# A change to a kernel

A Trainium2 kernel in raw Bass. Each change is traced through the code before it is run; then its result is given, and at the end why.

## The inputs

From the reference program:

~~~python
D_MODEL = 1024
BATCH = 1
SEQ = 512
DEPTH = 1
DEC_BATCH = 8
DEC_SEQ = 1
PAST_LEN = 512
PAGE_SIZE = 128
D_MIX = D_MODEL
H_A = 6
DK_A = 64
DV_A = 64
CHUNK_A = 64
H_B = 6
DK_B = 32
DV_B = 64
H_C = 4
DH_C = 64
DILATED_PAIRS = ((128, 1), (512, 4), (2048, 16))
QB_C = 128
QB_B = 128
N_GROUPS = 4
EXPERTS_PER_GROUP = 4
N_EXPERTS = N_GROUPS * EXPERTS_PER_GROUP
TOP_K_IN_GROUP = 2
D_FF_E = 512
PLE_DIM = 256
RMS_EPS = 1e-6
MASK_VALUE = -1e30
COL_SIZES = (H_A * DK_A, H_A * DK_A, H_A * DV_A, H_A * DV_A,
             H_B * 2 * DK_B, H_B * 2 * DK_B, H_B * DV_B,
             H_C * DH_C, H_C * DH_C, H_C * DH_C,
             H_C * DH_C, H_C * DH_C, H_C * DH_C,
             H_C * DH_C, H_C * DH_C, H_C * DH_C)
N_IN = 2 * H_A * DK_A + 2 * H_A * DV_A + 2 * H_B * 2 * DK_B + H_B * DV_B + 3 * len(DILATED_PAIRS) * H_C * DH_C
kernel_name = 'hybrid_hgrn2_diffattn_dilated_hmoe_step'
~~~

The reference program's inputs, by name, type and shape:

~~~text
x_prompt: float32 [1, 512, 1024]
x_sample: float32 [8, 1, 1024]
state_hgrn: float32 [1, 8, 6, 64, 64]
cache_k_diff: float32 [1, 40, 128, 6, 2, 32]
cache_v_diff: float32 [1, 40, 128, 6, 64]
cache_win128: float32 [1, 8, 128, 2, 4, 64]
cache_win512: float32 [1, 8, 512, 2, 4, 64]
cache_win2048: float32 [1, 8, 512, 2, 4, 64]
page_table: int32 [8, 4]
p_prompt: float32 [1, 1, 512, 256]
p_sample: float32 [1, 8, 1, 256]
norm_mix: float32 [1, 1024]
w_in: float32 [1, 1024, 4992]
hgrn_lb_logits: float32 [1, 384]
hgrn_norm: float32 [1, 64]
diff_lambda: float32 [1, 4, 32]
diff_norm: float32 [1, 64]
w_out: float32 [1, 1024, 1024]
norm_ffn: float32 [1, 1024]
router_group_w: float32 [1, 1024, 4]
router_group_b: float32 [1, 4]
router_expert_w: float32 [1, 1024, 16]
router_expert_b: float32 [1, 16]
moe_w_gate: float32 [1, 16, 1024, 512]
moe_w_up: float32 [1, 16, 1024, 512]
moe_w_down: float32 [1, 16, 512, 1024]
norm_ple: float32 [1, 1024]
ple_w_gate: float32 [1, 1024, 1024]
ple_w_proj: float32 [1, 256, 1024]
norm_final: float32 [1024]
~~~

## The kernel

This version passes the check below. Parts that the changes do not touch are left out, as marked.

~~~python
import numpy as np
import concourse.bass as bass
from concourse import mybir
from contextlib import ExitStack
F32 = mybir.dt.float32
BF16 = mybir.dt.bfloat16
I32 = mybir.dt.int32
U8 = mybir.dt.uint8
ALU = mybir.AluOpType
ACT = mybir.ActivationFunctionType
AX = mybir.AxisListType
P = 128
D = 1024
DC = D // P
SEQ = 512
NT = SEQ // P
NS = 8
NTOK = SEQ + NS
# ... lines 19 to 26 left out
NG = 3
WIN = (128, 512, 512)
DIL = (1, 4, 16)
NEG = -1e30
EPS = 1e-6
NGRP = 4
EPG = 4
NE = 16
FF = 512
FC = FF // P
PLE = 256
PC = PLE // P
MAXT = NE + (2 * NTOK - NE) // P
CAPW = FF * DC * 2 + D * FC
BIG = 1e30
SCALE_A = 64 ** -0.5
SCALE_B = 32 ** -0.5
SCALE_C = 64 ** -0.5
LAM_INIT = 0.8 - 0.6
LEVELS = 7
BIGT = 1e9
LN_SPLIT = 2.0 ** -63
C_COL = 7 * SLAB
def tile_rows(i):
    return P if i < NT else NS
PART = 2
PE_STEPS = ("lev_mm", "kt", "h_out", "h_state", "dst_v", "dst_o")
H_SHARE = 1.6
D_SHARE = 1.7
NEW_FILL = 4
ORDER = (0, 1, 2, 4, 5, 6, 7, 9, 11, 8, 10, 12, 3)
Q_LAG, Q_EVERY = 11, 5
C_PACE = dict(dec_wt=3, dec_v=2)
KR_EARLY = 4
RO_EVERY = 10
def projection_units():
    units = []
    for s in ORDER:
        col = s * SLAB
        if s < 7:
            kinds = ("FM", "FM", "TM", "TM", "FM", "FM", "TM")[s]
            if kinds == "FM":
                units += [("FM", s, c * P, P, (s, c)) for c in range(3)]
            else:
                units += [("TM", s, 0, SLAB, (s, i)) for i in range(NT)]
        else:
            g, half = divmod(col - C_COL, 768)
            if half == 0:
                units += [("FM", s, c * P, P, (7 + g, c)) for c in range(3)]
            else:
                units += [("FM", s, 0, P, (7 + g, 3))]
                units += [("TM", s, P, 2 * P, (7 + g, i)) for i in range(NT)]
        units.append(("SM", s, 0, SLAB, None))
        units[-1], units[-2] = units[-2], units[-1]
    out = []
    for n, un in enumerate(units):
        out.append(un)
        if n and units[n - 1][0] == "SM":
            out.append(("SS", units[n - 1][1], 0, SLAB, None))
    if out[-1][0] == "SM":
        out.append(("SS", out[-1][1], 0, SLAB, None))
    return out
def unit_marks(units):
    last = {sl: max(u for u in range(len(units)) if units[u][1] == sl and units[u][0] != "SS") for sl in range(NSLAB)}
    summed = {units[u][1]: u for u in range(len(units)) if units[u][0] == "SS"}
    return last, summed
def dilated_units():
    out = [("res", x, c) for x in range(NT) for c in range(2)]
    return out + [("band", x, c) for x in range(NT) for c in range(2)]
def unit_keys(n):
    kind, x, _ = dilated_units()[n]
    return 2 if kind == "res" or x else 1
def schedule(units):
    last, summed = unit_marks(units)
    steps, todo = [], [(u, c, c + PART) for u, un in enumerate(units) for c in ((0,) if un[0] == "SS" else range(0, DC, PART))]
    def project_one():
        u, c0, c1 = todo.pop(0)
        steps.append(("proj", u, c0, c1))
        at = ORDER.index(units[u][1])
        if u == last[units[u][1]] and c1 == DC and at + 2 < NSLAB:
            steps.append(("slab", at + 2))
            if at < 8:
                steps.extend([("copy", 1 + x, at) for x in range(2)])
            elif at < 10:
# ... lines 111 to 114 left out
    def weave(seq, share):
        owed = 0
        for st in seq:
            steps.append(st)
# ... lines 119 to 125 left out
    steps.append(("samp_t",))
    project(last[1] + 2)
    steps.append(("act_fn",))
    project(last[1] + 4)
    steps.append(("log_f",))
    project(max(last[2], summed[2]))
    steps.append(("state_in",))
    h = []
    nlev = NT * LEVELS
    j = 0
    h += [("lev_d", 0), ("lev_e", 0)]
    for i in range(NT):
        h += [("io_a", i), ("lev_mm", i, 0), ("io_b", i)]
        for l in range(1, LEVELS + 1):
            j = i * LEVELS + l - 1
            if j + 1 < nlev:
                h += [("lev_d", j + 1), ("lev_e", j + 1)]
            h += [("lev_q", j), ("lev_cp", i, l - 1), ("lev_mm", i, l)]
            if l == 3:
                h.append(("kt", i))
        h += [("lev_cp", i, LEVELS), ("h_out", i), ("h_state", i)]
    weave(h, H_SHARE)
    weave([("dst_v", b) for b in range(NS)] + [("dst_new",)], 0.3)
    for _ in range(NEW_FILL):
        project_one()
    steps.append(("dst_o",))
    steps.append(("state_out",))
    project(last[6])
    nd = NT * HB
    d = []
    for n in range(nd + 2):
        if n < nd:
            d.append(("d_s", n))
        if 1 <= n <= nd:
            d.append(("d_t", n - 1))
        if n >= 2:
# ... lines 162 to 174 stand in the diff
    keys, at_q = [("dec_q", b) for b in range(NS)], None
    fresh = True
    stop = len(units)
    owed = 0
    for k, st in enumerate(d):
        steps.append(st)
        owed += D_SHARE
        while todo and todo[0][0] < stop and owed >= 1:
            project_one()
            owed -= 1
        if at_q is None and todo[0][0] > summed[11]:
            at_q = k + Q_LAG
            steps += [("q_out",), ("cached", 0, 0), ("cached", 1, 0)]
        if at_q is not None and keys and k >= at_q:
            b = keys[0][1]
            steps.append(keys.pop(0))
            steps.append(("cached", b + 2, 0) if b + 2 < NS else ("cached", b + 2 - NS, 1))
            at_q = k + Q_EVERY
        if fresh and (not todo or todo[0][0] > summed[12]):
            fresh = False
            steps.append(("dec_new",))
    project(stop - 1)
    for _, b in keys:
        steps += [("dec_q", b), ("cached", b + 2, 0) if b + 2 < NS else ("cached", b + 2 - NS, 1)]
    if fresh:
        steps.append(("dec_new",))
    free, ro, n_ro, owed, open_ = 0, 0, 0, 0, True
    for k, st in enumerate(c):
        steps.append(st)
        if todo:
            project_one()
# ... lines 206 to 210 left out
        if not todo and k == ro:
            steps.append(("gate_mul",))
        if not todo and k > ro and (k - ro) % RO_EVERY == 2 and (k - ro) // RO_EVERY < NT:
            steps.append(("ro", (k - ro) // RO_EVERY))
            n_ro += 1
        if side and not todo and k >= free:
            steps.append(side.pop(0))
            kind = steps[-1]
            if kind[0] == "dec_v" and kind[1] % 2 and kind[1] // 2 + 2 < NS:
                steps.append(("cached", kind[1] // 2 + 2, 1))
            free = k + C_PACE.get(kind[0], 1)
    for kind in side:
        steps.append(kind)
        if kind[0] == "dec_v" and kind[1] % 2 and kind[1] // 2 + 2 < NS:
            steps.append(("cached", kind[1] // 2 + 2, 1))
    steps.append(("dec_out",))
    steps += [("ro", i) for i in range(n_ro, NT)]
    late = [("krows", u) for u in range(KR_EARLY, n_kr)]
    for i in range(NT):
        steps += [("mt", i)] + late[:1]
        late = late[1:]
        if i == 0:
            steps.append(("dec_join",))
    return steps + late + [("dec_sum",), ("ro", NT)]
def key_row_units():
    out = []
    for i in range(NT):
        out.append((i, (1, 2)))
    return out + [(i, None) for i in range(NT)] + [(NT - 1, (0,))]
def hybrid_kernel(nc, a, o):
    ctx = ExitStack()
    with ctx:
# ... lines 243 to 252 left out
        cF = EXPERT[:, at0:at0 + 12 * SEQ].rearrange("p (g q t) -> p g q t", g=NG, q=4)
        at0 += 12 * SEQ
# ... lines 255 to 267 left out
        S = EXPERT[:, at0:at0 + SLAB].rearrange("p (c n) -> p c n", c=3)
# ... lines 269 to 277 left out
        XM = sb("XM", [P, NT + 1, D])
# ... lines 279 to 283 left out
        dF_ = sb("dF", [P, 6 * SEQ])
# ... lines 285 to 287 left out
        wk = sb("wk", [P, 2, 3 * SEQ])
        work, work2 = wk[:, 0], wk[:, 1]
        PT = sb("PT", [P, 2, SEQ])
        ident = sb("ident", [P, P])
        ones = sb("ones", [P, P])
        identb = sb("identb", [P, P], BF16)
        mband = sb("mband", [P, 2 * P], BF16)
# ... lines 295 to 303 left out
        ps = ctx.enter_context(nc.psum_tensor("ps", [P, 8, 512], F32))
# ... lines 305 to 321 left out
        part = [kdil[0].rearrange("p g n -> p (g n)")[:, 0:SLAB], work[:, 2 * SEQ:2 * SEQ + SLAB]]
# ... lines 323 to 326 left out
        st0 = 2 * DC * SLAB + 12 * SEQ + 2 * NT * SLAB + (NT + 1) * SLAB + NT * NG * 256
        qrep = [aF_[:, k0:k0 + NQ], EXPERT[:, st0:st0 + NQ]]
        SC = aF_[:, k0 + NQ:k0 + NQ + 96].rearrange("p (g r) -> p g r", g=NG)
        SD = EXPERT[:, 2 * DC * SLAB + 12 * SEQ + 1152:2 * DC * SLAB + 12 * SEQ + 1536].rearrange("p (j r) -> p j r", j=PAGES)
# ... lines 331 to 337 left out
        kst = [[wk[:, k, 2 * SEQ:3 * SEQ] for k in range(2)], [EXPERT[:, z1 + k * SLAB:z1 + (k + 1) * SLAB] for k in range(2)]]
# ... lines 339 to 343 left out
        ds = EXPERT[:, 2 * DC * SLAB + 12 * SEQ:2 * DC * SLAB + 12 * SEQ + NT * SLAB]
# ... lines 345 to 362 left out
        names = """act_seq dve_seq pool_seq cload nload consts rstd_ok xn_ok xt_pe xt_ok gain_pe gain_ok unit_pe unit_ok outs
            tab_ok row_in row_exp samp_t_pe samp_t_ok prep_e prep_f prep_ln prep_ok
            lev_d lev_e lev_q lev_pe lev_cp io_d io_e io_ok kt_pe kt_ok h_out_pe h_out_ok h_st_pe h_st_ok
            d_s_pe d_max d_exp d_a d_t_pe d_t_ok d_o_pe d_o_ok c_s_pe c_max c_exp c_t_pe c_t_ok c_o_pe c_o_ok res_ok res_st res_ld mg_d mg_e
# ... lines 367 to 372 left out
        S_ = {n: sem(n) for n in names}
# ... lines 374 to 389 left out
        wflat = wk[:].rearrange("p a n -> p (a n)")
# ... lines 391 to 420 left out
        before = take(4, 4)
        place = [take(4) for _ in range(2)]
# ... lines 423 to 425 left out
        eq = [take(T5 * 5, 4) for _ in range(2)]
# ... lines 427 to 429 left out
        gm, gs, gw, e2, w1, w2 = (take(T5) for _ in range(6))
        t4 = take(T5, 4)
        m12, ek, rk, xk, qk, tk, mk = (take(2 * T5) for _ in range(7))
        q4 = take(2 * T5, 4)
        n4 = take(NE, 4)
        nx, incl, exc = (take(NE) for _ in range(3))
# ... lines 436 to 443 left out
        idxc = [take(1, dt=I32) for _ in range(2)]
# ... lines 445 to 454 left out
        plp_, prow, pTt = [], [], []
        for base, n_rows in ((z0, PP_EARLY), (CAPW + DC * FF, T5 - PP_EARLY)):
            plp_.append(EXPERT[:, base:base + PC * D].rearrange("p (c n) -> p c n", c=PC))
            base += PC * D
            prow += [EXPERT[:, base + k * PLE:base + (k + 1) * PLE] for k in range(n_rows)]
            base += n_rows * PLE
            pTt.append([EXPERT[:, base + k * PLE:base + (k + 1) * PLE].rearrange("p (c t) -> p c t", c=PC) for k in range(2)])
        assert base + 2 * PLE <= CAPW + 2 * DC * FF
        SEQ_P = (0, NT, 1, 2, 3)
        PG_AT = {(0, 0): 1, (0, 1): 2, (2, 0): 3, (1, 1): 4, (2, 1): 5, (3, 0): 6, (3, 1): 7, (4, 0): 8, (4, 1): 9}
        junk = wflat[:, 2 * D:3 * D]
        xflat = xT[:].rearrange("p c t -> p (c t)")
        pproj = [xflat[:, k * D:(k + 1) * D] for k in range(NT)] + [samp_[:, N_IN - D:N_IN]]
        assert off[0] <= N_IN - D
        ybuf = [[aflat[:, k * D:(k + 1) * D] for k in range(2)], [aflat[:, (2 + k) * D:(3 + k) * D] for k in range(2)]]
        UNITS = projection_units()
        NU = len(UNITS)
        LASTU, SUMU = unit_marks(UNITS)
        STEPS = schedule(UNITS)
        H_END = STEPS.index(("state_out",))
        LATER = {UNITS[st[1]][1] for st in STEPS[H_END:] if st[0] == "proj" and UNITS[st[1]][0] == "SM" and st[2] == 0}
        PART0_LAST = max(SUMU[sl] for sl in range(NSLAB) if sl not in LATER)
        CU = dilated_units()
        NCU = len(CU)
        xflat0 = xT[:].rearrange("p c t -> p (c t)")
        CW = 256 + 2 * HC
        assert NT * CW <= DC * NTOK - NS * SLAB
        resid = xflat0[:, 0:NT * CW].rearrange("p (r n) -> p r n", r=NT)
        res_d = dram("res_d", [SEQ, CW])
        resn = fst[:, 0:32].rearrange("p (i n) -> p i n", i=NT)
        bst = fst[:, 32:64].rearrange("p (i n) -> p i n", i=NT)
# ... lines 486 to 491 stand in the diff
        KR_ALL = [16 * sum(KR_DMAS[k::2]) for k in range(2)]
        KR_FIRST = [16 * sum(KR_DMAS[k:KR_EARLY:2]) for k in range(2)]
        WO_AT = {(0, 0): 1, (0, 1): 2, (1, 0): 3, (1, 1): 4, (2, 0): 5, (NT, 0): 6, (2, 1): 7, (3, 0): 8, (3, 1): 9}
        WO_ALL = 9
        KPER = 2 * PAGES // 2 + NG
        Q_STORES = 16 * 10
        block = ctx.enter_context(nc.Block())
        def f2(ap, n):
            return ap.unsqueeze(2).to_broadcast([ap.shape[0], ap.shape[1], n])
        def rows_of(buf, i):
            return buf[:, :, i * P:(i + 1) * P]
        @block.sync
        def _(sp):
            for i in range(NT + 1):
                src = a["x_prompt"][0, i * P:(i + 1) * P, :] if i < NT else a["x_sample"].rearrange("b t d -> (b t) d")
                sp.dma_start(XM[0:tile_rows(i), i, :], src).then_inc(xload[i], 16)
            w = a["w_in"][0].rearrange("(c p) n -> p c n", p=P)
            wins = [a["cache_win128"], a["cache_win512"], a["cache_win2048"]]
            outs = [0]
            def out(dst, src):
                outs[0] += 1
                sp.dma_start(dst, src).then_inc(S_["outs"], 16)
            def load_slab(at):
                if at >= 2:
                    sp.wait_ge(S_["unit_pe"], 1 + LASTU[ORDER[at - 2]])
                sl = ORDER[at]
                sp.dma_start(slab[at % 2], w[:, :, sl * SLAB:(sl + 1) * SLAB]).then_inc(slabload[at % 2], 16)
            def copy(g, b):
                n = WIN[g] - 1
                out(o["win_sample"][g][0, b, 0:n].rearrange("r k h d -> (r k h d)").rearrange("(a n) -> a n", a=16),
                    wins[g][0, b, 1:n + 1].rearrange("r k h d -> (r k h d)").rearrange("(a n) -> a n", a=16))
# ... lines 523 to 546 left out
            def cached(b, kv):
# ... lines 548 to 550 left out
                elif kv == 1 and b < 2:
                    sp.wait_ge(S_["kused"], NS - 1 + b)
                elif kv == 1:
# ... lines 554 to 567 left out
            def outputs():
# ... lines 569 to 576 left out
                for i in range(NT):
                    out(o["v_diff_prompt"][0, 0, i * P:(i + 1) * P].rearrange("t h d -> t (h d)"), bvT[:, i])
                    for g in range(NG):
                        lo = i * P - (SEQ - WIN[g])
# ... lines 581 to 652 left out
        def _(pool):
# ... lines 654 to 661 left out
            seq(g.memset(identb[:], 0.0))
            seq(g.memset(ident[:], 0.0))
            g.affine_select(out=identb[:], in_=identb[:], compare_op=ALU.not_equal, fill=1.0, base=0,
                            pattern=[[-1, P]], channel_multiplier=1).then_inc(S_["consts"], 1)
            g.affine_select(out=ident[:], in_=ident[:], compare_op=ALU.not_equal, fill=1.0, base=0,
# ... lines 667 to 673 left out
            seq(g.memset(mband[:], 0.0))
            seq(g.affine_select(out=mband[:, 0:P], in_=mband[:, 0:P], compare_op=ALU.is_ge, fill=NEG, base=0,
                                pattern=[[1, P]], channel_multiplier=-1))
            g.affine_select(out=mband[:, P:2 * P], in_=mband[:, P:2 * P], compare_op=ALU.is_ge, fill=NEG, base=0,
# ... lines 678 to 698 left out
            def krows(u):
# ... lines 700 to 706 left out
                for k, g in enumerate(groups):
                    lo = i * P - (SEQ - WIN[g])
# ... lines 709 to 711 left out
            def c_pv(n):
# ... lines 713 to 721 left out
            does = dict(krows=krows, c_pv=c_pv)
# ... lines 723 to 762 left out
        def _(act):
# ... lines 764 to 774 left out
            for i in range(NT + 1):
# ... lines 776 to 779 left out
                s.activation(rstd[0:r, i:i + 1], ssq[0:r, i:i + 1], ACT.Exp, scale=-0.5).then_inc(S_["rstd_ok"], 1)
# ... lines 781 to 789 left out
            s.activation(lb, lb, ACT.Exp).then_inc(S_["row_exp"], 1)
            act.wait_ge(S_["row_in"], 3)
            s.activation(tmp[:, 0:2], tmp[:, 0:2], ACT.Exp).then_inc(S_["row_exp"], 1)
            def proj(u, k0, k1):
# ... lines 794 to 805 left out
                elif kind == "SS":
                    src, dst = src[0:NS, 0:SLAB], samp[:, sl * SLAB:(sl + 1) * SLAB]
                elif kind == "TM":
# ... lines 809 to 811 left out
                else:
                    g, c = at
                    if g < 2:
                        dst = aF[:, g, c, 0:SEQ]
                    elif g < 7:
# ... lines 817 to 822 left out
            def samp_t():
                act.wait_ge(S_["samp_t_pe"], 1)
                s.activation(aF[:, 0:2, :, SEQ:NTOK].rearrange("p a c t -> p (a c) t"),
# ... lines 826 to 833 left out
            def log_f():
                s.preload_act_table_set("natural_log")
                for c in range(3):
                    act.wait_ge(S_["prep_f"], c + 1)
                    fb = wk[:].rearrange("p a n -> p (a n)")[:, c * NTOK:(c + 1) * NTOK]
# ... lines 839 to 845 left out
            def lev_e(j):
# ... lines 847 to 849 left out
                s.activation(Dv[:, :, 1], Dv[:, :, 1], ACT.Exp)
                s.activation(Dv[:, :, 0], Dv[:, :, 0], ACT.Exp, scale=-1.0).then_inc(S_["lev_e"], 1)
            def io_a(i):
# ... lines 853 to 855 left out
                s.activation(work2[:, 768:1152].rearrange("p (c t) -> p c t", c=3), rows_of(bF, i), ACT.Exp)
                s.activation(work2[:, 1152:1536], work2[:, 1152:1536], ACT.Exp, scale=-1.0).then_inc(S_["io_e"], 1)
# ... lines 858 to 865 left out
                s.activation(XM[:, i, 0:SLAB].rearrange("p (c e v) -> p c e v", c=3, e=2),
                             ps[:, 6, 0:SLAB].rearrange("p (c e v) -> p c e v", c=3, e=2),
                             ACT.Copy).then_inc(S_["h_out_ok"], 1)
            def d_s(n):
                act.wait_ge(S_["d_max"], n + 1)
                if n == 0:
                    act.wait_ge(S_["s_new"], 1)
                K = (n // HB + 1) * P
                if n >= 2:
                    act.wait_ge(S_["d_t_pe"], n - 1)
                for m in range(2):
                    last = s.activation(wk[:, n % 2, m * SEQ:m * SEQ + K], ps[:, 2 + 2 * (n % 2) + m, 0:K], ACT.Exp,
                                        bias=negm[:, 2 * (n % 2) + m:2 * (n % 2) + m + 1],
                                        accum_out=den[:, 2 * (n % 2) + m:2 * (n % 2) + m + 1])
                last.then_inc(S_["d_exp"], 1)
            def d_t(n):
                K = (n // HB + 1) * P
                act.wait_ge(S_["d_t_pe"], n + 1)
                if n >= 2:
                    act.wait_ge(S_["d_o_pe"], n - 1)
                s.activation(PT[:, n % 2, 0:K], ps[:, 6, 0:K], ACT.Copy).then_inc(S_["d_t_ok"], 1)
            def d_pv(n):
                i, h = divmod(n, HB)
                if h == HB - 1:
                    act.wait_ge(S_["d_o_pe"], n + 1)
                    s.activation(XM[:, i, SLAB:2 * SLAB], ps[:, 7, 0:SLAB], ACT.Copy).then_inc(S_["d_o_ok"], 1)
            def stats(n):
                kind, x, c = CU[n]
                if kind == "res":
                    return resid[:, x, 256 + 2 * c:258 + 2 * c], resid[:, x, 260 + 2 * c:262 + 2 * c]
                return bst[:, x, 2 * c:2 * c + 2], bst[:, x, HC + 2 * c:HC + 2 * c + 2]
# ... lines 897 to 909 stand in the diff
                N = 2 * unit_keys(n) * P
                act.wait_ge(S_["c_t_pe"], n + 1)
                if n >= 2:
                    act.wait_ge(S_["c_o_pe"], n - 1)
                else:
                    act.wait_ge(S_["d_o_pe"], NT * HB)
                s.activation(PT[:, n % 2, 0:N], ps[:, 6, 0:N], ACT.Copy).then_inc(S_["c_t_ok"], 1)
            def c_pv(n):
                kind, x, c = CU[n]
                if kind == "res" and c == 1:
                    act.wait_ge(S_["c_o_pe"], n + 1)
                    s.activation(resid[:, x, 0:256], ps[:, 7, 0:256],
                                 ACT.Copy).then_inc(S_["res_ok"], 1)
                if kind == "band" and c == 1:
                    act.wait_ge(S_["mg_d"], x + 1)
                    g_ = mgw[x % 2]
                    s.activation(g_[:, 0:2 * HC], g_[:, 0:2 * HC], ACT.Exp).then_inc(S_["mg_e"], 1)
            def krows(u):
                i, groups = KU[u]
                act.wait_ge(S_["kr_pe"], u + 1)
                if u >= 2:
                    act.wait_ge(kr_out[u % 2], 16 * sum(KR_DMAS[u % 2:u:2]))
                if u == KR_EARLY:
                    act.wait_ge(S_["ot_pe"], 2)
                stage = kst[u >= KR_EARLY][u % 2]
                w = SLAB if groups is None else 256 * len(groups)
                s.activation(stage[:, 0:w], ps[:, u % 2, 0:w], ACT.Copy).then_inc(S_["kr_ok"], 1)
            def dec_soft():
                act.wait_ge(S_["row_ok"], 1)
                s.activation(RD, RD, ACT.Exp, bias=st96[:, 0:1], accum_out=st96[:, 1:2])
                s.activation(RC, RC, ACT.Exp, bias=st32[:, 0:1], accum_out=st32[:, 1:2]).then_inc(S_["row_exp"], 1)
# ... lines 941 to 944 left out
            def dst_v(b):
                if b == 0:
                    act.wait_ge(S_["h_st_ok"], NT)
                    act.wait_ge(S_["h_out_pe"], NT)
                    s.activation(fex, bF[:, :, SEQ:NTOK], ACT.Exp).then_inc(S_["row_exp"], 1)
            def ro(i):
# ... lines 951 to 953 left out
                s.activation(q, q, ACT.Exp, scale=-0.5).then_inc(S_["ro_e"], 1)
# ... lines 955 to 960 left out
            does = dict(proj=proj, samp_t=samp_t, act_fn=act_fn, log_f=log_f, gate_fn=gate_fn, lev_e=lev_e, io_a=io_a, kt=kt, h_out=h_out, d_s=d_s,
                        d_t=d_t, d_pv=d_pv, c_s=c_s, c_t=c_t, c_pv=c_pv, krows=krows, dec_soft=dec_soft, dst_v=dst_v,
# ... lines 963 to 967 left out
            def inv_rms(i, sem_name):
# ... lines 969 to 972 left out
                s.activation(rstd[0:r, i:i + 1], ssq[0:r, i:i + 1], ACT.Exp, scale=-0.5).then_inc(S_[sem_name], 1)
# ... lines 974 to 1008 left out
            s.activation(t4, t4, ACT.Exp).then_inc(S_["gexp"], 1)
            act.wait_ge(S_["rt_e"], 2)
            s.activation(e2, e2, ACT.Exp).then_inc(S_["gexp"], 1)
# ... lines 1012 to 1051 left out
            def rms(p, ready, sem_name):
# ... lines 1053 to 1057 left out
                s.activation(rstd[0:r, i:i + 1], ssq[0:r, i:i + 1], ACT.Exp, scale=-0.5).then_inc(S_[sem_name], 1)
# ... lines 1059 to 1099 left out
        def _(dve):
# ... lines 1101 to 1130 left out
            seq(v.tensor_reduce(sel4, ident[:].rearrange("p (a n) -> p n a", a=4)[:, 0:NS, :], AX.X, ALU.add))
            v.tensor_copy(xS[:, :, 0:NS], xT[:, :, SEQ:NTOK]).then_inc(S_["xt_ok"], 1)
# ... lines 1133 to 1146 left out
            v.tensor_reduce(tmp[:, 0:2], small[:, 320:384].rearrange("p (a d) -> p a d", a=2), AX.X,
# ... lines 1148 to 1173 left out
            def act_fn():
# ... lines 1175 to 1178 left out
                for c in range(3):
                    fb = wk[:].rearrange("p a n -> p (a n)")[:, c * NTOK:(c + 1) * NTOK]
# ... lines 1181 to 1184 left out
            def log_f():
                for c in range(3):
                    fb = wk[:].rearrange("p a n -> p (a n)")[:, c * NTOK:(c + 1) * NTOK]
# ... lines 1188 to 1230 left out
            def lev_cp(i, l):
# ... lines 1232 to 1235 left out
                for e in range(2):
                    att = work2[:, e * SLAB:(e + 1) * SLAB].rearrange("p (c t) -> p c t", c=3)
                    src = ps[:, 2 + 2 * (k % 2) + e, 0:SLAB].rearrange("p (c t) -> p c t", c=3)
                    if l == 0:
                        last = v.tensor_tensor(att, src, ident[:].unsqueeze(1).to_broadcast([P, 3, P]), ALU.mult)
# ... lines 1241 to 1263 left out
                    seq(v.tensor_tensor(Sadd, src, bm, ALU.mult))
                    seq(v.tensor_tensor(S, S, f2(ebl, P), ALU.mult))
                    v.tensor_tensor(S, S, Sadd, ALU.add).then_inc(S_["h_st_ok"], 1)
                else:
                    dve.wait_ge(S_["consts"], 5)
                    v.tensor_tensor(S, src, bm, ALU.mult).then_inc(S_["h_st_ok"], 1)
                dve.wait_ge(S_["h_st_ok"], i + 1)
            def d_s(n):
                if n:
                    weigh(n - 1)
                K = (n // HB + 1) * P
                dve.wait_ge(S_["d_s_pe"], n + 1)
                if n >= 2:
                    dve.wait_ge(S_["d_exp"], n - 1)
                v.tensor_reduce(negm[:, 2 * (n % 2):2 * (n % 2) + 2], ps[:, 2 + 2 * (n % 2):4 + 2 * (n % 2), 0:K],
                                AX.X, ALU.max, negate=True).then_inc(S_["d_max"], 1)
            def d_t(n):
                if n == NT * HB - 1:
                    weigh(n)
            def weigh(n):
                K = (n // HB + 1) * P
                dve.wait_ge(S_["d_exp"], n + 1)
                r = rec[:, 2 * (n % 2):2 * (n % 2) + 2]
                W = wk[:, n % 2, :]
                seq(v.reciprocal(r, den[:, 2 * (n % 2):2 * (n % 2) + 2]))
                seq(v.tensor_scalar(r[:, 1:2], r[:, 1:2], nlam, None, ALU.mult))
                seq(v.tensor_scalar(W[:, 0:K], W[:, 0:K], r[:, 0:1], None, ALU.mult))
                v.scalar_tensor_tensor(out=W[:, 0:K], in0=W[:, SEQ:SEQ + K], scalar=r[:, 1:2], in1=W[:, 0:K],
                                       op0=ALU.mult, op1=ALU.add).then_inc(S_["d_a"], 1)
            def c_s(n):
                kind, x, c = CU[n]
# ... lines 1295 to 1301 stand in the diff
                if kind == "res" or c == 0:
                    return
                g_ = mgw[x % 2]
                if x == 0:
                    dve.wait_ge(S_["res_ld"], 32)
                dve.wait_ge(S_["c_exp"], n + 1)
                dve.wait_ge(S_["c_max"], n + 1)
                both = g_[:, 0:2 * HC].rearrange("p (a h) -> p a h", a=2)
                top, tot = g_[:, 8:12], g_[:, 12:16]
                seq(v.tensor_tensor(top, resn[:, x, 0:HC], bst[:, x, 0:HC], ALU.min))
                v.tensor_tensor(g_[:, 0:HC], top, bst[:, x, 0:HC], ALU.subtract)
                v.tensor_tensor(g_[:, HC:2 * HC], top, resn[:, x, 0:HC], ALU.subtract).then_inc(S_["mg_d"], 1)
                dve.wait_ge(S_["mg_e"], x + 1)
                v.tensor_tensor(g_[:, 16:20], g_[:, 0:HC], bst[:, x, HC:2 * HC], ALU.mult)
                seq(v.tensor_tensor(tot, g_[:, HC:2 * HC], resn[:, x, HC:2 * HC], ALU.mult))
                seq(v.tensor_tensor(tot, tot, g_[:, 16:20], ALU.add))
                seq(v.reciprocal(tot, tot))
                seq(v.tensor_tensor(both, both, tot.unsqueeze(1).to_broadcast([P, 2, HC]), ALU.mult))
                out = XM[:, x, 2 * SLAB:D]
                seq(v.tensor_tensor(out.rearrange("p (h d) -> p h d", h=HC), out.rearrange("p (h d) -> p h d", h=HC),
                                    f2(g_[:, HC:2 * HC], 64), ALU.mult))
                dve.wait_ge(S_["c_o_pe"], n + 1)
                for h in range(HC):
                    last = v.scalar_tensor_tensor(out=out[:, 64 * h:64 * h + 64],
                                                  in0=ps[:, 7, 64 * h:64 * h + 64],
                                                  scalar=g_[:, h:h + 1], in1=out[:, 64 * h:64 * h + 64],
                                                  op0=ALU.mult, op1=ALU.add)
                last.then_inc(S_["c_o_ok"], 1)
            samp3 = samp[:, C_COL:].rearrange("b (g s n) -> b g s n", g=NG, s=3)
            def dec_new():
                dve.wait_ge(S_["unit_ok"], SUMU[12] + 1)
                seq(v.tensor_reduce(hms, ident[0:96, 0:96].rearrange("p (b r) -> p r b", b=NS), AX.X, ALU.add))
                seq(v.tensor_reduce(mB, ident[0:96, 0:96].rearrange("p (b r) -> p b r", b=NS), AX.X, ALU.add))
                seq(v.tensor_reduce(hsel, ident[0:32, 0:32].rearrange("p (b r) -> p r b", b=NS), AX.X, ALU.add))
                seq(v.tensor_reduce(mC, ident[0:32, 0:32].rearrange("p (b r) -> p b r", b=NS), AX.X, ALU.add))
                seq(v.tensor_reduce(st96[:, 3:4], hms.rearrange("p (h m) -> p m h", m=2)[:, 1:2, :], AX.X, ALU.add))
# ... lines 1338 to 1341 left out
                seq(v.tensor_reduce(snd, dcst[:, 0:SLAB].rearrange("p (r d) -> p r d", d=32), AX.X, ALU.add))
                for g in range(NG):
                    seq(v.tensor_tensor(dcst[:, 0:256], samp3[:, g, 0], samp3[:, g, 1], ALU.mult))
                    seq(v.tensor_reduce(snc[:, g], dcst[:, 0:256].rearrange("p (r d) -> p r d", d=64), AX.X, ALU.add))
                seq(v.tensor_tensor(MD.rearrange("p (b r) -> p b r", b=NS), snd.unsqueeze(1).to_broadcast([NS, NS, 12]),
                                    f2(ident[0:NS, 0:NS], 12), ALU.mult))
                for g in range(NG):
                    last = v.tensor_tensor(MC[:, g], snc[:, g].unsqueeze(1).to_broadcast([NS, NS, HC]),
                                           f2(ident[0:NS, 0:NS], HC), ALU.mult)
                last.then_inc(S_["dec_row"], 1)
            def dec_q(b):
                kp, kd = kpage[b % 2], kdil[b % 2]
                dve.wait_ge(S_["bq_ok"], b + 1)
                v.tensor_reduce(SD[:, :, 12 * b:12 * b + 12], kp.rearrange("p j (r d) -> p j r d", d=32), AX.X, ALU.add)
                v.tensor_reduce(SC[:, 0:2, 4 * b:4 * b + 4], kd[:, 0:2].rearrange("p g (r d) -> p g r d", d=64),
                                AX.X, ALU.add)
                v.tensor_reduce(SC[0:32, 2, 4 * b:4 * b + 4], kd[0:32, 2].rearrange("p (r d) -> p r d", d=64), AX.X,
                                ALU.add).then_inc(S_["kused"], 1)
            def dec_soft():
# ... lines 1361 to 1365 left out
                v.tensor_reduce(st96[:, 0:1], RD, AX.X, ALU.max, negate=True)
                v.tensor_reduce(st32[:, 0:1], RC, AX.X, ALU.max, negate=True).then_inc(S_["row_ok"], 1)
# ... lines 1368 to 1378 left out
            def dec_wt():
                dve.wait_ge(S_["bq_ok"], NS + 1)
                dve.wait_ge(S_["dec_pe"], 2)
                for j in range(PAGES):
                    v.tensor_reduce(ADz[:, j, :, 0:HB],
                                    ps[:, 0, j * 96:(j + 1) * 96].rearrange("p (b h m) -> p b h m", b=NS, m=2), AX.X, ALU.add)
# ... lines 1385 to 1387 left out
                v.tensor_reduce(anew[:, 0:6], ps[0:NS, 1, 128:140].rearrange("p (h m) -> p h m", m=2), AX.X, ALU.add)
# ... lines 1389 to 1400 left out
            def dst_v(b):
# ... lines 1402 to 1406 left out
                for e in range(2):
                    h = slice(64 * e, 64 * e + 64)
                    last = v.tensor_tensor(stK[h, b], vb[h, :, e],
                                           f2(kF[h, :, SEQ + b], 64), ALU.mult)
                last.then_inc(S_["kv_ok"], 1)
            def dst_new():
# ... lines 1413 to 1418 left out
                seq(v.tensor_tensor(Qz, id8.rearrange("p (b e) -> p b e", b=NS).unsqueeze(1).to_broadcast([P, 3, NS, NS]),
                                    qF[:, :, SEQ:NTOK].unsqueeze(3).to_broadcast([P, 3, NS, NS]), ALU.mult))
# ... lines 1421 to 1443 left out
            def ro(i):
# ... lines 1445 to 1451 left out
                X = XM[:, i, 0:2 * SLAB]
                sq = rosq
                X3 = X.rearrange("p (h v) -> p h v", h=12)
                seq(v.tensor_tensor(sq, X, X, ALU.mult))
                v.tensor_reduce(q, sq.rearrange("p (h v) -> p h v", h=12), AX.X, ALU.add).then_inc(S_["ro_sq"], 1)
                dve.wait_ge(S_["ro_e"], i + 1)
                seq(v.tensor_tensor(X3, X3, f2(q, 64), ALU.mult))
                v.tensor_tensor(X[:, 0:SLAB], X[:, 0:SLAB], gT[:, i], ALU.mult)
# ... lines 1460 to 1480 left out
            does = dict(act_fn=act_fn, log_f=log_f, gate_fn=gate_fn, lev_d=lev_d, lev_q=lev_q, lev_cp=lev_cp, io_a=io_a, io_b=io_b, h_state=h_state,
                        d_s=d_s, d_t=d_t, c_s=c_s, c_pv=c_pv, dec_new=dec_new, dec_q=dec_q, dec_soft=dec_soft, dec_norm=dec_norm, gate_mul=gate_mul,
# ... lines 1483 to 1561 left out
            v.tensor_reduce(rs, G, AX.X, ALU.add)
            seq(v.tensor_reduce(cs, G.rearrange("p s e f -> p s f e"), AX.X, ALU.add))
# ... lines 1564 to 1578 left out
            def pick(out, values):
                seq(v.tensor_tensor(twice, O4, values, ALU.mult))
                seq(v.tensor_reduce(out, t12, AX.X, ALU.add))
            seq(v.tensor_reduce(gm, gl, AX.X, ALU.max))
# ... lines 1583 to 1589 left out
            seq(v.tensor_reduce(nx, n4, AX.X, ALU.add))
# ... lines 1591 to 1595 left out
            seq(v.tensor_reduce(qk, q4, AX.X, ALU.add))
# ... lines 1597 to 1607 left out
            seq(v.tensor_reduce(tabf[:, NE:MAXT], xcmp, AX.X, ALU.add))
# ... lines 1609 to 1622 left out
            seq(v.tensor_reduce(gs, t4, AX.X, ALU.add))
# ... lines 1624 to 1672 left out
            def gate_columns(p):
# ... lines 1674 to 1680 left out
                elif p >= 2:
# ... lines 1682 to 1706 left out
        def _(pe):
# ... lines 1708 to 1710 left out
            t.transpose(ps[:, 7, 0:27], work2[0:27, 0:P], ident[0:27, 0:27]).then_inc(S_["gain_pe"], 1)
            for i in range(NT + 1):
# ... lines 1713 to 1716 left out
                for c in range(DC):
                    last = t.transpose(ps[:, 2 * (i % 2) + c // 4, (c % 4) * P:(c % 4) * P + r],
                                       XM[0:r, i, c * P:(c + 1) * P], ident[0:r, 0:r])
                last.then_inc(S_["xt_pe"], 1)
            pe.wait_ge(S_["xt_ok"], 2 * (NT + 1) + 1)
            def proj(u, k0, k1):
# ... lines 1723 to 1729 left out
                for c in range(k0, k1):
                    if kind == "FM":
                        last = t.matmul(ps[:, u % 2, :], W_[:, c, c0:c0 + w], xT[:, c, 0:SEQ],
                                        start=(c == 0), stop=(c == DC - 1))
                    elif kind == "TM":
                        i = at[1]
                        rows_ = cols(xT[:, c, 0:SEQ])[:, i] if at[0] > 7 else xT[:, c, i * P:(i + 1) * P]
                        last = t.matmul(ps[:, u % 2, 0:w], rows_,
                                        W_[:, c, c0:c0 + w], start=(c == 0), stop=(c == DC - 1))
                    elif kind == "SM":
# ... lines 1740 to 1745 left out
            def samp_t():
                pe.wait_ge(S_["unit_ok"], SUMU[1] + 1)
                for c in range(6):
                    last = t.transpose(ps[:, 2, 8 * c:8 * c + 8], samp[:, c * P:(c + 1) * P], ident[0:NS, 0:NS])
# ... lines 1750 to 1768 left out
            def kt(i):
# ... lines 1770 to 1772 left out
                for c in range(3):
                    last = t.transpose(ps[:, 7, c * P:(c + 1) * P], work2[:, 1152 + c * P:1152 + (c + 1) * P], ident[:])
# ... lines 1775 to 1795 left out
            def d_s(n):
                i, h = divmod(n, HB)
                K = (i + 1) * P
# ... lines 1799 to 1805 left out
                for m in range(2):
                    r = slice(64 * e + 32 * m, 64 * e + 32 * m + 32)
                    t.matmul(ps[:, 2 + 2 * (n % 2) + m, 0:K], dF[r, 0, c, i * P:(i + 1) * P], dF[r, 1, c, 0:K],
                             start=True, stop=False)
                for m in range(2):
                    last = t.matmul(ps[:, 2 + 2 * (n % 2) + m, i * P:K], identb[:], mband[:, P:2 * P],
                                    start=False, stop=True)
                last.then_inc(S_["d_s_pe"], 1)
            def d_t(n):
                i = n // HB
                pe.wait_ge(S_["d_a"], n + 1)
                if n >= 1:
                    pe.wait_ge(S_["d_t_ok"], n)
                else:
                    pe.wait_ge(S_["s_o_ok"], 1)
                for k in range(i + 1):
                    last = t.transpose(ps[:, 6, k * P:(k + 1) * P], wk[:, n % 2, k * P:(k + 1) * P], ident[:])
                last.then_inc(S_["d_t_pe"], 1)
            def d_pv(n):
                i, h = divmod(n, HB)
                pe.wait_ge(S_["d_t_ok"], n + 1)
                if h == 0:
                    if i:
                        pe.wait_ge(S_["d_o_ok"], i)
                    else:
                        pe.wait_ge(S_["h_st_ok"], NT)
                for k in range(i + 1):
                    last = t.matmul(ps[:, 7, h * 64:h * 64 + 64], PT[:, n % 2, k * P:(k + 1) * P],
                                    bvT[:, k, h * 64:h * 64 + 64], start=(k == 0), stop=(k == i))
                last.then_inc(S_["d_o_pe"], 1)
            def c_s(n):
                kind, x, c = CU[n]
                K = unit_keys(n) * P
# ... lines 1839 to 1855 stand in the diff
                pe.wait_ge(S_["c_exp"], n + 1)
                if n:
                    pe.wait_ge(S_["c_t_ok"], n)
                else:
                    pe.wait_ge(S_["d_t_ok"], NT * HB)
                nk = unit_keys(n)
# ... lines 1862 to 1868 stand in the diff
                pe.wait_ge(S_["c_t_ok"], n + 1)
                if n == 0:
                    pe.wait_ge(S_["d_o_ok"], NT)
                elif c == 0 and kind == "res":
                    pe.wait_ge(S_["res_ok"], x)
                elif c == 0 and x == 0:
                    pe.wait_ge(S_["res_ok"], NT)
                elif c == 0:
                    pe.wait_ge(S_["c_o_ok"], x)
                nk = unit_keys(n)
                for e in range(2):
                    h = 2 * c + e
                    to = ps[:, 7, h * 64:h * 64 + 64]
                    for k in range(nk):
                        vals = cvT[:, 1 + k, x] if kind == "res" else cvT[:, 0, x + 1 - nk + k]
                        last = t.matmul(to, PT[:, n % 2, (e * nk + k) * P:(e * nk + k + 1) * P],
                                        vals[:, h * 64:h * 64 + 64], start=(k == 0), stop=(k == nk - 1))
                last.then_inc(S_["c_o_pe"], 1)
            def krows(u):
                i, groups = KU[u]
                if u == 0:
                    pe.wait_ge(S_["row_ok"], 1)
                elif u == KR_EARLY:
                    pe.wait_ge(S_["pv_ok"], 2 * NS)
                    pe.wait_ge(S_["row_exp"], 6)
                elif u >= 2:
                    pe.wait_ge(S_["kr_ok"], u - 1)
                if groups is None:
                    blocks = [dF[:, 1, c, i * P:(i + 1) * P] for c in range(3)]
                else:
                    blocks = [cF[:, g, 2 + c, i * P:(i + 1) * P] for g in groups for c in range(2)]
                for k, b in enumerate(blocks):
                    last = t.transpose(ps[:, u % 2, k * P:(k + 1) * P], b, ident[:])
                last.then_inc(S_["kr_pe"], 1)
            def dec_soft():
# ... lines 1904 to 1906 left out
                for j in range(PAGES):
                    t.transpose(ps[0:96, 0, j * P:(j + 1) * P], SD[:, j, :], ident[:])
                t.transpose(ps[0:32, 1, 0:P], SC[:, 0, :], ident[:])
                t.transpose(ps[0:32, 1, P:2 * P], SC[:, 1, :], ident[:])
                t.transpose(ps[0:32, 1, 2 * P:2 * P + 32], SC[0:32, 2, :], ident[0:32, 0:32])
# ... lines 1912 to 1916 left out
            def dec_wt():
                pe.wait_ge(S_["dec_row"], 2)
                pe.wait_ge(S_["kr_ok"], KR_EARLY)
                for j in range(PAGES):
                    t.transpose(ps[:, 0, j * 96:(j + 1) * 96], RD[:, j * P:(j + 1) * P], ident[0:96, 0:96])
                t.transpose(ps[:, 1, 0:32], RC[:, 0:P], ident[0:32, 0:32])
                t.transpose(ps[:, 1, 32:64], RC[:, P:2 * P], ident[0:32, 0:32])
                t.transpose(ps[0:32, 1, 64:96], RC[:, 2 * P:2 * P + 32], ident[0:32, 0:32])
# ... lines 1925 to 1928 left out
            def dst_v(b):
# ... lines 1930 to 1932 left out
                elif b >= 2:
                    pe.wait_ge(S_["kv_ok"], b - 1)
                t.matmul(ps[:, 6 + b % 2, 0:SLAB], ident[0:NS, b:b + 1].to_broadcast([NS, P]),
# ... lines 1936 to 1976 left out
            def mt(i):
# ... lines 1978 to 1980 left out
                if i == 0:
                    pe.wait_ge(S_["c_exp"], NCU)
                    pe.wait_ge(S_["res_st"], 16 * NT)
                elif i == NT:
                    pe.wait_ge(S_["dec_done"], 1)
                elif i >= 2:
                    pe.wait_ge(S_["mt_ok"], i - 1)
                b = MT_BANK[i]
                for c in range(DC):
                    last = t.transpose(ps[:, b + c // 4, (c % 4) * P:(c % 4) * P + r], XM[0:r, i, c * P:(c + 1) * P],
                                       ident[0:r, 0:r])
                last.then_inc(S_["mt_pe"], 1)
            does = dict(proj=proj, samp_t=samp_t, lev_mm=lev_mm, kt=kt, h_out=h_out, h_state=h_state, d_s=d_s,
                        d_t=d_t, d_pv=d_pv, c_s=c_s, c_t=c_t, c_pv=c_pv, krows=krows, dec_soft=dec_soft,
# ... lines 1995 to 1998 left out
            def rows_to_columns(src, r, bank):
                for c in range(DC):
                    last = t.transpose(ps[:, bank + c // 4, (c % 4) * P:(c % 4) * P + r], src[0:r, c * P:(c + 1) * P],
                                       ident[0:r, 0:r])
# ... lines 2003 to 2072 left out
            def pcolumns(i):
# ... lines 2074 to 2080 left out
                for c in range(PC):
                    last = t.transpose(ps[:, 2 + i % 2, c * P:c * P + r], prow[i][0:r, c * P:(c + 1) * P], ident[0:r, 0:r])
# ... lines 2083 to 2127 left out
            def products(j1, b):
                pe.wait_ge(S_["h_ok"], j1)
                for c in range(FC):
                    last = t.transpose(ps[:, 2 + 2 * b, c * P:(c + 1) * P], hb[b][:, c * P:(c + 1) * P], ident[:])
# ... lines 2132 to 2250 left out
~~~

## The check

Each version is built for the chip and then run in the instruction-level simulator with its race detector on. The run must end, and the outputs must be finite and agree with the reference within bounds. A version can fail by a data race, a semaphore race, a deadlock, NaN or inf, wrong values, a read of memory that it has not written, or a refusal by the build. The simulator fills memory that was never written with NaN and refuses most reads of bytes that still belong to an earlier tile.

## Change 1, to the kernel above

~~~diff
--- before.py
+++ after.py
@@ -162,13 +162,13 @@
             d.append(("d_pv", n - 2))
     c = []
     nc_ = 4 * NT
-    for n in range(nc_ + 2):
+    for n in range(nc_ + 3):
         if n < nc_:
             c.append(("c_s", n))
-        if 1 <= n <= nc_:
-            c.append(("c_t", n - 1))
-        if n >= 2:
-            c.append(("c_pv", n - 2))
+        if 2 <= n <= nc_ + 1:
+            c.append(("c_t", n - 2))
+        if n >= 3:
+            c.append(("c_pv", n - 3))
     n_kr = len(key_row_units())
     side = [("dec_soft",), ("krows", 0), ("dec_norm",)] + [("krows", u) for u in range(1, KR_EARLY)] + [("dec_wt",)]
     side += [("dec_v", u) for u in range(2 * NS)]
@@ -486,6 +486,8 @@
         mgw = [fst[:, 64 + 24 * k:88 + 24 * k] for k in range(2)]
         def cols(ap):
             return ap.rearrange("p (s r) -> p r s", r=4)
+        cwk = [wk[:, n % 2, (n // 2) * SEQ:(n // 2 + 1) * SEQ].rearrange("p (e k) -> p e k", e=2) for n in range(4)]
+        cps = [ps[:, 2 + n // 2 * 2:4 + n // 2 * 2, n % 2 * 256:n % 2 * 256 + 256] for n in range(4)]
         MT_BANK = [2, 4, 2, 4, 0]
         KU = key_row_units()
         KR_DMAS = [len(gs_ or (0,)) for _, gs_ in KU]
@@ -897,13 +899,13 @@
             def c_s(n):
                 K = unit_keys(n) * P
                 act.wait_ge(S_["c_max"], n + 1)
-                if n < 2:
+                if n < 4:
                     act.wait_ge(S_["d_t_pe"], NT * HB)
                 else:
-                    act.wait_ge(S_["c_t_pe"], n - 1)
+                    act.wait_ge(S_["c_t_pe"], n - 3)
                 nm, dn = stats(n)
                 for e in range(2):
-                    last = s.activation(wk[:, n % 2, e * 2 * P:e * 2 * P + K], ps[:, 2 + 2 * (n % 2) + e, 0:K], ACT.Exp,
+                    last = s.activation(cwk[n % 4][:, e, 0:K], cps[n % 4][:, e, 0:K], ACT.Exp,
                                         bias=nm[:, e:e + 1], accum_out=dn[:, e:e + 1])
                 last.then_inc(S_["c_exp"], 1)
             def c_t(n):
@@ -1295,7 +1297,7 @@
                 K = unit_keys(n) * P
                 dve.wait_ge(S_["c_s_pe"], n + 1)
                 nm = resid[:, x, 256 + 2 * c:258 + 2 * c] if kind == "res" else bst[:, x, 2 * c:2 * c + 2]
-                v.tensor_reduce(nm, ps[:, 2 + 2 * (n % 2):4 + 2 * (n % 2), 0:K], AX.X, ALU.max,
+                v.tensor_reduce(nm, cps[n % 4][:, :, 0:K], AX.X, ALU.max,
                                 negate=True).then_inc(S_["c_max"], 1)
             def c_pv(n):
                 kind, x, c = CU[n]
@@ -1839,17 +1841,17 @@
                 if n == 0:
                     pe.wait_ge(S_["unit_ok"], max(LASTU[12], SUMU[12]) + 1)
                     pe.wait_ge(S_["d_exp"], NT * HB)
-                elif n >= 2:
-                    pe.wait_ge(S_["c_exp"], n - 1)
+                elif n >= 4:
+                    pe.wait_ge(S_["c_exp"], n - 3)
                 own = slice(x * P, (x + 1) * P)
                 for g in ((1, 2) if kind == "res" else (0,)):
                     for e in range(2):
                         r = slice(64 * e, 64 * e + 64)
-                        to = ps[:, 2 + 2 * (n % 2) + e, (g - 1) * P:g * P] if g else ps[:, 2 + 2 * (n % 2) + e, 0:K]
+                        to = cps[n % 4][:, e, (g - 1) * P:g * P] if g else cps[n % 4][:, e, 0:K]
                         keys = cF[r, g, 2 + c, own] if g else cF[r, g, 2 + c, (x + 1) * P - K:(x + 1) * P]
                         t.matmul(to, cF[r, g, c, own], keys, start=(g < 2), stop=False)
                 for e in range(2):
-                    last = t.matmul(ps[:, 2 + 2 * (n % 2) + e, 0:K], identb[:],
+                    last = t.matmul(cps[n % 4][:, e, 0:K], identb[:],
                                     mres[:] if kind == "res" else mband[:, 2 * P - K:2 * P], start=False, stop=True)
                 last.then_inc(S_["c_s_pe"], 1)
             def c_t(n):
@@ -1862,7 +1864,7 @@
                 for e in range(2):
                     for k in range(nk):
                         last = t.transpose(ps[:, 6, (e * nk + k) * P:(e * nk + k + 1) * P],
-                                           wk[:, n % 2, e * 2 * P + k * P:e * 2 * P + (k + 1) * P], ident[:])
+                                           cwk[n % 4][:, e, k * P:(k + 1) * P], ident[:])
                 last.then_inc(S_["c_t_pe"], 1)
             def c_pv(n):
                 kind, x, c = CU[n]
~~~

### Trace

1. Hunks in order.
- `schedule`: the c pipeline becomes c_s(n), c_t(n-2), c_pv(n-3), with trips to nc_+3.
- New views `cwk` (SBUF wk) and `cps` (PSUM banks 2 to 5), four slots each.
- ACT `c_s`: thresholds on d_t_pe and c_t_pe; reads cps, writes cwk.
- DVE `c_s`: the max reads cps.
- PE `c_s`: c_exp threshold; matmuls write cps.
- PE `c_t`: transposes read cwk.

2. Schedule. NT=4, so nc_=16 and n runs over 0..18. c_s covers 0..15. `2 <= n <= nc_ + 1` gives c_t(0) at n=2 and c_t(15) at n=17. `n >= 3` gives c_pv(0) at n=3 and c_pv(15) at n=18. Each kind has 16 entries and the list still has 48. First trips: c_s0; c_s1; c_s2, c_t0; c_s3, c_t1, c_pv0. `dilated_units` also gives 8+8=16 units, so counts agree.

3. Shape of the views. wk is [128, 2, 1536]. cwk[0] is row 0, columns 0:512; cwk[1] is row 1, 0:512; cwk[2] is row 0, 512:1024; cwk[3] is row 1, 512:1024. Each splits into e=2 by 256, and K is 128 or 256, so it fits. Index is one partition dimension plus two free dimensions, legal. cps[0] is banks 2:4, columns 0:256; cps[1] is banks 2:4, columns 256:512; cps[2] is banks 4:6, 0:256; cps[3] is banks 4:6, 256:512. A matmul output `cps[n % 4][:, e, 0:K]` stays inside one bank (256 fp32 = 1 KiB).

4. Does the new half of wk clash with the d units? `weigh(n)` reads `W[:, SEQ:SEQ + K]`, columns 512:1024, then raises d_a. PE d_t waits d_a >= n+1 and raises d_t_pe. ACT c_s for n<4 waits d_t_pe >= 24, so all reads of 0:1024 are over. The staging `kst` uses columns 1024:1536, disjoint. Whether the omitted decode lines borrow columns 512:1024 during c cannot be seen. Nothing printed does.

5. Reuse of cwk. ACT c_s(4) waits c_t_pe >= 1, which is c_t(0), the reader of slot 0. c_s(9) waits 6, which is c_t(5), slot 1. c_s(15) waits 12, c_t(11), slot 3. Each names unit n-4, as needed. PE `c_t` waits c_exp >= n+1 before reading. The same slot index is used by writer and reader.

6. Is there a deadlock? At trip 4, PE c_s(4) wants c_exp >= 1. ACT issued exp(0) at trip 0, needing only c_max 1 and d_t_pe 24. ACT c_s(4) wants c_t_pe 1; PE issued c_t(0) at trip 2, waiting d_t_ok 24 and c_exp 1. PE c_t(1) wants c_t_ok 1, and ACT c_t(0) sits one trip earlier. PE c_pv(n) waits c_t_ok n+1, issued by ACT in the preceding trip. PE c_pv(2) is res x=1, c=0: res_ok >= 1, raised by ACT c_pv(1) one trip earlier. DVE c_pv(9) wants mg_e 1, which ACT gives in its own c_pv(9) after mg_d 1; c_o_pe 10 comes from PE, whose c steps up to there need no help from DVE beyond c_max. Everything waited on sits earlier in the list or, within one step, ahead of the waiter in that step's own chain, so no cycle appears.

7. Accumulation bits with two units in one bank. Unit 0 writes banks 2 and 3 with g=1 `start=True`, then g=2 `start=False` at columns 128:256, where the bits are clear and it overwrites, then the mask adds over 0:256. Unit 1 then starts at 256:384 of the same banks. The PSUM page says that the start clears bits, not data, over the whole bank in the written quadrants. Unit 0's group is already closed, since matmuls complete in program order, so its sums stand. Unit 1's g=2 overwrites at 384:512 because unit 1's own start cleared those bits. Band unit 9 (x=0, c=1) starts with K=128 at 256:384; band unit 11 has K=256. Values are sound.

8. Overwrite of the same bytes in cps. PE c_s(5) writes slot 1 and waits c_exp >= 2, so exp(1) has read it. DVE's max(1) preceded exp(1) through c_max. c_s(15) waits 12, exp(11). Byte by byte the slots are ordered.

9. Are bank accesses ordered too? Before, the neighbours n and n+1 sat on banks 2,3 and 4,5, and n+2 waited c_exp >= n+1, so a bank pair belonged to one unit at a time. Now units 0 and 1 share banks 2 and 3 on all 128 partitions.
PE c_s(0) ends with c_s_pe = 1. DVE, released by `dve.wait_ge(S_["c_s_pe"], n + 1)` with 1, reads banks 2:4, columns 0:256. PE's next c unit is c_s(1): n=1 meets neither `n == 0` nor `n >= 4`, so there is no wait at all in c_s. It writes banks 2 and 3, columns 256:512, while DVE reads them.

10. Could a step in between order them? c_t(0), which waits c_exp >= 1, used to stand after c_s(1) too, but harmlessly, since the banks differed; it now stands after c_s(2). Between c_s(0) and c_s(1) only a possible `project_one` or left-out steps can fall. PE proj's wait lines are left out; it writes banks 0 and 1. For a middle trip: c_s(9) writes banks 2,3 upper and waits c_exp >= 6. Unit 8 holds banks 2,3 lower; its max and exp need c_max 9 and c_exp 9. Before c_s(9) PE passes c_t(6), c_exp >= 7, and c_pv(5). None reaches 9. So c_s(9) is unordered against DVE's max(8) and ACT's exp(8). The last pair, 14 and 15, is alike: c_s(15) waits 12, and c_t(12) before it waits 13.

11. A second pairing: ACT exp(0) reads banks 2,3 after c_max 1, while DVE max(1) reads the same banks after c_s_pe 2. DVE `c_s` has no wait on c_exp. Two readers on different engines also collide by the PSUM page, which counts reads against reads, and disjoint columns do not help. The hardware neither stalls nor arbitrates, it raises PSUM_COLLISION.

12. Remaining places. mt(0) writes banks 2,3 after c_exp 16, sound. Statistics go to per-unit columns of resid and bst, so deeper lag overwrites none; mgw[x % 2] is still used in order within ACT and DVE with mg_d and mg_e. PT keeps two slots, guarded by c_o_pe n-1 and c_t_ok. The ro steps touch XM columns 0:768, away from 768:1024.

13. Weighing. Byte hazards, bits, counts and order all close. What stays open is bank sharing: PE's write of unit n+1 against DVE's and ACT's reads of unit n, for every even n, with no ordering semaphore, and back to back in time. It is met at the first pair of c units. The forecast is a PSUM bank conflict, reported as a data race.

Verdict before the run: it fails with a data race (chance of passing: 9 in 100).

### Result

The version failed with a data race.

~~~text
PsumBankConflict: PSUM bank conflict (core 0): DVE READ(ps) and the earlier PE WRITE(ps) both use PSUM bank 2, partitions 0-31, and nothing orders them: the earlier instruction is PE instruction #1089 and engine DVE is only synchronized with PE instructions through #1084.
Prior Instruction I-5435 :  PE Matmult out=[dt.float32@ps_set+1280:[[4096, 128], [1, 256]]] in=[dt.bfloat16@mres_set:[[256, 128], [1, 256]], dt.bfloat16@identb_set:[[128, 128], [1, 128]]] start_tensor_calc=False stop_tensor_calc=True tile_size=(128, 128) tile_position=(0, 0) 
Current Instruction I-3368 : DVE TensorReduce wait:S[c_s_pe]>=1 out=[dt.float32@xT_set+256:[[4160, 128], [1, 2]]] in=[dt.float32@ps_set+1024:[[4096, 128], [512, 2], [1, 256]]] op=AluOpType.max axis=AxisListType.X negate=True  update:S[c_max]++1
~~~

## Trying a fix

Step 9 found it. The prior matmul writes `ps_set+1280`, unit 1's upper half of bank 2; the DVE's `c_s_pe` >= 1 reduction reads unit 0 from `ps_set+1024`. Pairing units n and n+2, with `c_exp` >= n-1, also closes steps 10 and 11 and preserves the added lag.

~~~diff
--- before.py
+++ after.py
@@ -488,5 +488,5 @@
             return ap.rearrange("p (s r) -> p r s", r=4)
         cwk = [wk[:, n % 2, (n // 2) * SEQ:(n // 2 + 1) * SEQ].rearrange("p (e k) -> p e k", e=2) for n in range(4)]
-        cps = [ps[:, 2 + n // 2 * 2:4 + n // 2 * 2, n % 2 * 256:n % 2 * 256 + 256] for n in range(4)]
+        cps = [ps[:, 2 + n % 2 * 2:4 + n % 2 * 2, n // 2 * 256:n // 2 * 256 + 256] for n in range(4)]
         MT_BANK = [2, 4, 2, 4, 0]
         KU = key_row_units()
@@ -1842,6 +1842,6 @@
                     pe.wait_ge(S_["unit_ok"], max(LASTU[12], SUMU[12]) + 1)
                     pe.wait_ge(S_["d_exp"], NT * HB)
-                elif n >= 4:
-                    pe.wait_ge(S_["c_exp"], n - 3)
+                elif n >= 2:
+                    pe.wait_ge(S_["c_exp"], n - 1)
                 own = slice(x * P, (x + 1) * P)
                 for g in ((1, 2) if kind == "res" else (0,)):
~~~

Neighbouring units now use different bank pairs. Before unit n writes a pair, exp(n-2) has finished, and max(n-2) preceded it through `c_max`, so both readers are ordered. The awaited exp was issued two trips earlier and needs only c_t(n-6), so no cycle appears. The four `cwk` slots and the later c_t and c_pv stay. The remaining risk is a left-out decode line that uses columns 512:1024 of `wk`. Chance of passing: 88 in 100.

The patched version passed the check.

The patched version passed, so the bank conflict is cured in the simulator; it was not run on a chip. The `cwk` slots and the lag of c_t and c_pv stay. Given up is issuing c_s(n) before exp(n-2) finishes, so `cps` is four slots in name, with two units' scores outstanding; exp(n-3) had to finish first in change 1 too, since c_t(n-3) stands before c_s(n) on PE and waits for `c_exp` >= n - 2. The forecast's "needs only c_t(n-6)" is wrong: exp(n-2) also waits for `c_max` n-1, and for n below 6 it needs `d_t_pe` instead. The cited decode lines were unseen.

## Why change 1 failed

The rule is the Trainium skill's, on its PSUM page: two engines may not access one bank and 32-partition quadrant at once, even in disjoint columns. Before the change, neighbouring units had separate bank pairs, and `c_exp` >= n - 1 held each rewrite behind its readers. A chip would be harmed if the accesses overlap: the page gives `PSUM_COLLISION`, status 1004 and mostly wrong read data.

The trace in hindsight. Steps 9 and 10 decided it, and they hold: the message names the pair of accesses that step 9 predicted.

Step 11's second conflict, ACT's exp(0) against DVE's max(1), was not reported, since the run stopped at the first. The patched version lacks it: those units lie in different bank pairs, and max(2) waits for a `c_s_pe` that needs `c_exp` 1.

Step 4 left open whether unseen decode lines use columns 512:1024 of `wk`. The patched version keeps the four `cwk` slots and passed, so the check found no clash there. Step 10 rested partly on left-out lines between c_s(0) and c_s(1); the message shows that no sufficient synchronization stood there.

To carry over. When a deeper pipeline packs two units into column halves of one PSUM bank, check each engine's reads and writes of one half against every other engine's reads and writes of the neighbouring half, by bank and quadrant; waits sized for reuse of the same bytes need not cover them.
